# A change to a kernel

A Trainium2 kernel in raw Bass. Each change is traced through the code before it is run; then its result is given, and at the end why.

## The inputs

From the reference program:

~~~python
D_MODEL = 1024
BATCH = 1
SEQ = 512
DEPTH = 2
DEC_BATCH = 8
DEC_SEQ = 4
PAST_LEN = 4096
PAGE_SIZE = 128
N_MIXERS = 2
N_A = (DEPTH + 1) // 2
N_B = DEPTH // 2
H_A = 8
DV_A = D_MODEL // H_A
DK_A = DV_A // 2
CHUNK_A = 64
IN_A = 2 * H_A * DK_A + 2 * D_MODEL + 2 * H_A
CONV_W = 3
D_FF = 4 * D_MODEL
N_MOD = 6
EPS = 1e-6
kernel_name = "mlstm_shortconv_hybrid_step"
_drawn_inputs = setup_inputs
def setup_inputs(seed: int = 0) -> dict:
    key = jax.random.key(seed)
    ks = jax.random.split(key, 24)
    def nrm(k, shape, s):
        return jax.random.normal(k, shape, jnp.float32) * s
    d = D_MODEL
    return {
        "x_prompt": nrm(ks[0], (BATCH, SEQ, d), 1.0),
        "x_sample": nrm(ks[1], (DEC_BATCH, DEC_SEQ, d), 1.0),
        "c_prompt": nrm(ks[2], (BATCH, d), 1.0),
        "c_sample": nrm(ks[3], (DEC_BATCH, d), 1.0),
        "state_mlstm_C": nrm(ks[4], (N_A, DEC_BATCH, H_A, DK_A, DV_A), DK_A ** -0.5),
        "state_mlstm_n": nrm(ks[5], (N_A, DEC_BATCH, H_A, DK_A), DK_A ** -0.5),
        "state_mlstm_m": nrm(ks[6], (N_A, DEC_BATCH, H_A), 1.0),
        "state_conv": nrm(ks[7], (N_B, DEC_BATCH, CONV_W - 1, d), 1.0),
        "ada_w": nrm(ks[8], (DEPTH, d, N_MOD * d), d ** -0.5),
        "ada_b": nrm(ks[9], (DEPTH, N_MOD * d), 0.02),
        "norm_g": 1.0 + nrm(ks[10], (DEPTH, 2, d), 0.02),
        "final_norm_g": 1.0 + nrm(ks[11], (d,), 0.02),
        "mlstm_w_in": nrm(ks[12], (N_A, d, IN_A), d ** -0.5),
        "mlstm_b_gates": jnp.concatenate([nrm(ks[13], (N_A, H_A), 0.1),
                                          3.0 + nrm(ks[14], (N_A, H_A), 0.1)], axis=-1),
        "mlstm_head_g": 1.0 + nrm(ks[15], (N_A, d), 0.02),
        "mlstm_w_out": nrm(ks[16], (N_A, d, d), d ** -0.5),
        "conv_w_in": nrm(ks[17], (N_B, d, 3 * d), d ** -0.5),
        "conv_w": nrm(ks[18], (N_B, CONV_W, d), CONV_W ** -0.5),
        "conv_w_out": nrm(ks[19], (N_B, d, d), d ** -0.5),
        "mlp_w_up": nrm(ks[20], (DEPTH, d, D_FF), d ** -0.5),
        "mlp_w_down": nrm(ks[21], (DEPTH, D_FF, d), D_FF ** -0.5),
    }
def setup_inputs(seed=0):
    import zlib
    import numpy as np
    out = dict(_drawn_inputs(seed))
    spreads = {}
    factors = {'final_norm_g': 2.752, 'mlstm_head_g': 6.181}
    for name, (base, spread) in spreads.items():
        noise = np.random.default_rng([zlib.crc32(name.encode()), seed]).standard_normal(out[name].shape)
        drawn = base * np.exp(spread * noise) if base else spread * noise
        out[name] = __import__('jax').numpy.asarray(drawn.astype(out[name].dtype))
    for name, factor in factors.items():
        out[name] = (out[name] * factor).astype(out[name].dtype)
    return out
~~~

## The kernel

This version passes the check below. Parts that the changes do not touch are left out, as marked.

~~~python
import concourse.bass as bass
from concourse import mybir
from contextlib import ExitStack
F32 = mybir.dt.float32
F32R = mybir.dt.float32r
ALU = mybir.AluOpType
ACT = mybir.ActivationFunctionType
AX = mybir.AxisListType
P = 128
D = 1024
KT = D // P
SEQ, SB, ST = 512, 8, 4
PH, SH = SEQ // 2, SB * ST // 2
HALF = PH + SH
TOK = 2 * HALF
NS = SB * ST
NSEQ = 1 + SB
H, DK, DV = 8, 64, 128
DVA = DV + 1
NJ = SEQ // P
# ... lines 21 to 26 left out
SLOTS, RAWS, ADAS, LEAD = 4, 2, 2, 3
NMOD = 6
# ... lines 29 to 35 left out
LAST_COL = HALF + PH - 1
T_QK, T_V, T_O, T_WOUT, T_MLP0, T_MLP0L, T_MLP0_LAST = 0, 8, 16, 24, 32, 48, 80
T_CG, T_XT, T_BG, T_COUT, T_MLP1, T_MLP1_LAST, T_END = 96, 104, 112, 120, 128, 176, 192
G_QK, G_V, G_O, G_WOUT, G_MLP0, G_MLP0L, G_MLP0_LAST = 0, 8, 16, 24, 32, 48, 80
G_CG, G_XT, G_BG, G_COUT, G_MLP1, G_MLP1_LAST = 96, 104, 112, 120, 128, 176
# ... lines 41 to 48 stand in the diff
X_NORM0, X_Y, X_NORM1, X_NORM2, X_NORM3 = 0, 8, 16, 24, 32
FAST = (T_MLP0L, T_MLP0L + 16, T_MLP0_LAST, T_MLP1 + 16, T_MLP1 + 32, T_MLP1_LAST)
FAST0 = 3
T_RAW4 = T_MLP0L
SQUARE_AT = {3: (0,), 4: (1, 2), 5: (3,), 6: (4,), 7: (5, 6)}
# ... lines 54 to 75 left out
        self.engine, self.sem, self.n = engine, sem, 0
    def link(self, ins):
        ins.then_inc(self.sem, 1)
        self.n += 1
        self.engine.wait_ge(self.sem, self.n)
def halves(ap):
    return ap.rearrange("p (h c) -> p h c", h=2)
def prompt(ap):
    return halves(ap)[:, :, 0:PH]
def sample(ap):
    return halves(ap)[:, :, PH:HALF]
# ... lines 87 to 90 left out
def build_program(nc, ins, outs):
    ctx = ExitStack()
    with ctx:
        base = (nc.sbuf_base + 63) // 64 * 64
        mark = {"at": base}
        def sb(name, shape, dt=F32, at=None):
            n = 4
            for s in shape[1:]:
                n *= s
            n = (n + 31) // 32 * 32
            if at is None:
                at = mark["at"]
                mark["at"] += n
            return nc.alloc_sbuf_tensor_at(name, shape, dt, offset=at)
# ... lines 105 to 110 left out
        ROW = TOK * 4
        at_x = region(KT * ROW)
        xT = sb("xT", [P, KT, TOK], at=at_x)
# ... lines 114 to 120 left out
        num_s = sb("num_s", [P, H // 4, DVA], at=at_s + 4096)
        qe = sb("qe", [P, H // 2, NS], at=at_s + 4096 + NUMB)
        Cfin = sb("Cfin", [P, H // 2, DVA], at=at_s + 4608 + NUMB)
        assert 4608 + 2 * SEQ * 4 + 3 * NUMB + 4 * (H // 2) * DVA <= KT * ROW
# ... lines 125 to 131 stand in the diff
        Hh = sb("Hh", [P, KT, TOK], F32R, at=at_h)
# ... lines 133 to 138 stand in the diff
        qs = sb("qs", [P, H // 2, NS], at=at_t)
        ks = sb("ks", [P, H // 2, NS], at=at_t + 512)
        tok = sb("tok", [P, 3, NJ, H], at=at_t + 1024)
        yrow = sb("yrow", [P, NJ, D], at=at_X)
        yrow_s = sb("yrow_s", [NS, D], at=at_X + NJ * D * 4)
        raw = sb("raw", [P, RAWS, KT, P])
        aring = sb("aring", [P, ADAS, 2, QW])
# ... lines 146 to 149 left out
        early0 = sb("early0", [P, 8, 2, QW], at=at_w)
        modT = sb("modT", [P, 2 * NMOD, KT, NSEQ])
        gain = sb("gain", [P, KT, NSEQ])
        par0 = sb("par0", [P, P])
# ... lines 154 to 156 left out
        cpad = sb("cpad", [P, KT, GW])
        at_row = region(D * 4)
        adaT = sb("adaT", [P, KT, GW], at=at_row)
# ... lines 160 to 179 left out
        samp = sb("samp", [P, KT, NS], at=at_n)
        acc = sb("acc", [P, TOK], at=at_n + ROW)
        xr = sb("xr", [P, TOK], at=at_n + 2 * ROW)
        hb = [sb(f"hb{i}", [P, TOK], at=at_n + (3 + i) * ROW) for i in range(2)]
# ... lines 184 to 195 left out
        at_f = region(2 * 4 * ROW + KT * ROW + NJ * H * DK * 4)
        qT = sb("qT", [P, H // 2, SEQ], at=at_f)
        kT = sb("kT", [P, H // 2, SEQ], at=at_f + 8192)
        Yh = sb("Yh", [P, KT, TOK], F32R, at=at_f)
# ... lines 200 to 205 stand in the diff
        rows = [rows_all[:, i, :] for i in range(6)]
        erow = sb("erow", [H, SEQ - P], at=at_f + 14 * ROW)
        gw = 8 * 40 * 4
        graw = sb("graw", [P, KT, 40], at=at_f + 14 * ROW)
        gh = sb("gh", [P, KT, 40], F32R, at=at_f + 14 * ROW + gw)
        gl = sb("gl", [P, KT, 40], F32R, at=at_f + 14 * ROW + 2 * gw)
# ... lines 212 to 226 left out
        XN = (None, (Yh, Yl), (Xh, Xl), (Xh, Xl))
# ... lines 228 to 243 left out
        B = ctx.enter_context(nc.psum_tensor("B", [P, 4, 512], F32))
        B4, B5, B7, B6 = [B[:, i, :] for i in range(4)]
        rstd = B[:, 1:3, 0:HALF]
        SUMS = 500
        ada_out = B4[:, 0:KT * GW]
        def ada_tile(a):
            if a >= QUADS * KT and a % 4 == 3:
                return free_l[:, 0:4, HALF:HALF + QW // 2].rearrange("p (r h) c -> p r h c", h=2)
            if a >= QUADS * KT:
                return aring2[:, a % 4]
            if a >= RING * KT:
# ... lines 255 to 261 stand in the diff
        edec = nc.dram_tensor("edec", [H, SEQ - P], F32, kind="Internal").ap()
        negm = nc.dram_tensor("negm", [H, SEQ], F32, kind="Internal").ap()
        s_raw = [sem(f"raw_in{i}") for i in range(RAWS)]
        s_early = [sem(f"early_in{i}") for i in range(ADA_RING)]
        s_ada = [sem(f"ada_in{i}") for i in range(ADAS)]
        s_ada2 = [sem(f"ada_late_in{i}") for i in range(4)]
        s_bat = sem("ada_batch_in")
        s_au = sem("ada_tile_used")
# ... lines 270 to 275 left out
        s_tr = sem("ada_turned")
        s_mod = sem("mod_ready")
        s_kx = sem("x_operand")
        s_hh = sem("norm_h")
        s_hhi = sem("norm_hi")
# ... lines 281 to 284 left out
        s_root = sem("rms_spread")
        s_sm, s_smh = sem("norm_sample"), sem("norm_sample_hi")
        s_acc = sem("squares_summed")
        s_v, s_a, s_p = sem("vector_chain"), sem("scalar_chain"), sem("gpsimd_chain")
        s_xin = [sem(f"x_in{i}") for i in range(NJ + 1)]
        s_xsq, s_hx = sem("x_squared"), sem("norm_0_full")
# ... lines 291 to 294 left out
        s_xt, s_xe, s_xst, s_xse = sem("x_turned"), sem("x_stored"), sem("xs_turned"), sem("xs_stored")
# ... lines 296 to 329 left out
        s_gn, s_xph, s_xp, s_xps, s_sc = sem("gain_ready"), sem("raw_x_high"), sem("raw_x"), sem("raw_x_samples"), sem("first_tiles_scaled")
# ... lines 331 to 370 left out
        def ada_fetch(queue, a):
            n, quad, k = ADA_ORDER[a // KT], a // 4 % 2, 2 * (a % 4)
            src = ins["ada_w"][n // NMOD].rearrange("(k p) n -> p k n", p=P)
            c = n % NMOD * D + QW * quad
            if a >= QUADS * KT and a % 4 == 3:
                for r in range(2):
                    queue.dma_start(ada_tile(a)[:, r], src[:, k + r, c:c + QW].rearrange("p (h c) -> p h c", h=2))\
                        .then_inc(s_ada2[3], 16)
                return
            queue.dma_start(ada_tile(a), src[:, k:k + 2, c:c + QW])\
                .then_inc(s_ada2[a % 4] if a >= QUADS * KT else s_ada2[a % ADAS] if a >= RING * KT else s_bat if a >= BATCH * KT else s_ada[a % ADAS] if a >= ADA_RING else s_early[a], 16)
        @block.sync
        def _(sp):
# ... lines 384 to 395 left out
            nc.sync.dma_start(crow[0:1, :], ins["c_prompt"]).then_inc(s_cin, 16)
            nc.sync.dma_start(crow[1:NSEQ, :], ins["c_sample"]).then_inc(s_cin, 16)
            for a in range(2):
                ada_fetch(nc.sync, a)
# ... lines 400 to 408 stand in the diff
            unit(T_V, w_in, D, order=range(3))
            nc.sync.dma_start(nrow[0:SB * H // 2, :], ins["state_mlstm_n"][0].rearrange("b (a h) d -> (b a) (h d)", h=2)).then_inc(s_nin, 16)
            def state_rows(c, a):
                return c.rearrange("b (a h) d e -> a (h d) b e", h=2)[a]
            sp.wait_ge(s_kx, X_NORM0 + KT)
# ... lines 414 to 424 left out
            for part in range(2):
                for k in range(4 * part, 4 * part + 4):
                    nc.sync.dma_start(xT[:, k, :], xspill[:, k * TOK:(k + 1) * TOK]).then_inc(s_back[part], 16)
# ... lines 428 to 470 left out
        def _(act):
            chain = Count(act, s_a)
            def hi(t, j=None, per=0):
                if t >= T_END:
                    return
                if fast_of(t) is not None:
                    hi_group(fast_of(t)[1], 0, t - fast_of(t)[1])
                    return
                raw_wait(act, t)
                if t >= SLOTS and fast_of(t - SLOTS) is not None:
                    v, u = fast_of(t - SLOTS)
                    act.wait_ge(s_pu, NP * (PAIRS * v + 3) + min(2 * (t - u - KT) + 2, NP))
                elif t >= SLOTS:
                    act.wait_ge(s_used, at(t - SLOTS + 1, j, per))
                else:
                    act.wait_ge(s_au, 8)
                nc.scalar.activation(wh[:, t % SLOTS], raw_of(t), ACT.Copy).then_inc(s_hi, 1)
# ... lines 488 to 562 left out
            def to_own(func):
                def evac(t, g, j, per_t, per_g):
# ... lines 565 to 571 left out
                    nc.scalar.activation(halves(dst[:, :]), slot(g), func).then_inc(s_ev, 1)
                return evac
            def to_v(t, g, j, per_t, per_g):
# ... lines 575 to 577 left out
                nc.scalar.activation(halves(stage[g % 2][:, :]), slot(g), ACT.Copy).then_inc(s_ev, 1)
            def to_qk(t, g, j, per_t, per_g):
# ... lines 580 to 582 left out
                nc.scalar.activation(dst_s[:, m % 4, :].rearrange("p (h c) -> p h c", h=2), slot(g)[:, :, PH:HALF], ACT.Copy).then_inc(s_dr, 1)
                nc.scalar.activation(dst[:, m % 4, :].rearrange("p (h c) -> p h c", h=2), slot(g)[:, :, 0:PH], ACT.Copy).then_inc(s_ev, 1)
            def to_u(t, g, j, per_t, per_g):
# ... lines 586 to 590 left out
                nc.scalar.activation(
                    u[:, m, 2 + SEQ:UROW].rearrange("p (h b t) -> p h b t", h=2, t=2 + ST)[:, :, :, 2:2 + ST],
                    ps[:, :, PH:HALF].rearrange("p h (b t) -> p h b t", t=ST), ACT.Copy).then_inc(s_ev, 1)
            def ada_next(k):
                act.wait_ge(s_au, 2 * (k + 1))
                for a in range(2 * (k + 1), min(2 * (k + 2), BATCH * KT)):
                    ada_fetch(nc.scalar, a)
            def ring_next(k):
                if k == 4 * RING - 1:
                    act.wait_ge(s_cud, 1)
                act.wait_ge(s_au, 2 * (k + 1))
                for a in range(2 * (k + 1), 2 * (k + 2)):
                    ada_fetch(nc.scalar, a)
            def quad_next(n, q):
                act.wait_ge(s_au, KT * n + 4 * q)
                for a in range(KT * n + 4 * q, KT * n + 4 * q + 4):
                    ada_fetch(nc.scalar, a)
            def batch_next(n, i):
                act.wait_ge(s_used, done(T_MLP0 + FIRST))
# ... lines 610 to 616 stand in the diff
            def first_unit(n, t0, g0, layer, which, finish, evac, after={}, ada=None, squares=None):
                raw_hi(n, KT - 1)
                hi(t0 + LEAD)
                norm_hi(n, layer, which, (0,))
                finish(n, 0, g0)
# ... lines 622 to 641 left out
            def first_square(v, g0, m):
                act.wait_ge(s_ev, done(g0 + m + 1))
# ... lines 644 to 651 left out
            def first_relu(n, o, g):
# ... lines 653 to 655 left out
                nc.scalar.activation(sample(s), sample(s), ACT.Relu).then_inc(s_ev, 1)
            def first_u(n, o, g):
# ... lines 658 to 660 left out
                nc.scalar.activation(u[:, o, 2 + SEQ:UROW].rearrange("p (h b t) -> p h b t", h=2, t=2 + ST)[:, :, :, 2:2 + ST],
                                     sample4(s), ACT.Copy).then_inc(s_ev, 1)
# ... lines 663 to 675 left out
            def mixed(t0, g0, n, evac, j=None, per_t=0, per_g=0, per_n=0, after={}, ada_after=ADA_AFTER, raws=None):
                for m in range(KT):
                    t = t0 + m
                    if t != T_QK and m != 1:
                        hi(t + LEAD, j, per_t)
                    if m == 0:
                        hi(t + 1 + LEAD, j, per_t)
                    if evac is not None:
                        evac(t, g0 + m, j, per_t, per_g)
                    if m in after:
                        after[m]()
                    if raws is not None and m:
# ... lines 688 to 713 stand in the diff
                    if k == 0:
                        samples()
            pin = [(parrow0[0:96, :], ins["ada_b"].rearrange("l (a p) -> (l a) p", p=P)),
                   (parrow0[96:128, :], ins["norm_g"].rearrange("l w (a p) -> (l w a) p", p=P)),
# ... lines 718 to 723 left out
            nc.scalar.activation(cexp[:, :, :], B5[:, 0:KT * NSEQ].rearrange("p (k c) -> p k c", k=KT), ACT.Exp,
                                 scale=-1.0).then_inc(s_silu, 1)
# ... lines 726 to 732 left out
                last.then_inc(s_xsq, 1)
            for k in range(KT):
                act.wait_ge(s_xt, k + 1)
                nc.scalar.activation(prompt(xT[:, k, :]), G[:, k % 4, :].rearrange("p (h c) -> p h c", h=2),
# ... lines 737 to 744 stand in the diff
            chain.link(nc.scalar.activation(rows[1][:, :], rows[0][:, :], ACT.Exp, scale=-1.0))
            nc.scalar.activation(rows[2][:, :], rows[1][:, :], ACT.Ln, bias=1.0).then_inc(s_ra, 1)
            def rows_prompt():
                act.wait_ge(s_rv, 2)
# ... lines 749 to 757 left out
            def rows_sample():
                act.wait_ge(s_rv, 3)
                nc.scalar.activation(sample(rows[1][:, :]), sample(rows[1][:, :]), ACT.Exp)
                nc.scalar.activation(sample(rows[2][:, :]), sample(rows[2][:, :]), ACT.Exp).then_inc(s_ra, 1)
            def query_decays(a):
# ... lines 763 to 766 left out
                else:
                    act.wait_ge(s_em, 16)
                    act.wait_ge(s_kx, X_NORM0 + KT)
                for h2 in range(2):
                    h = 2 * a + h2
                    nc.scalar.dma_start(qdec[a % 2][DK * h2:DK * (h2 + 1), :], edec[h:h + 1, :].broadcast_to((DK, SEQ - P))).then_inc(s_qin[a % 2], 16)
            def maxima_out():
# ... lines 774 to 777 left out
                for hf in range(2):
                    nc.scalar.dma_start(outs[8][0, 4 * hf:4 * hf + 4].rearrange("b h -> h b"),
                                        sample4(rows[0][:, :])[:, hf, :, ST - 1]).then_inc(s_bo, 16)
            def rows_out():
                nc.scalar.dma_start(negm.rearrange("h (a c) -> h a c", a=2), prompt(rows[4][:, :])).then_inc(s_nm, 16)
# ... lines 783 to 902 left out
            for j in range(2):
                scale = rms[:, 1, j:j + 1]
# ... lines 905 to 907 left out
        def _(pool):
# ... lines 909 to 935 left out
            gates = ins["mlstm_w_in"][0].rearrange("(k p) n -> p k n", p=P)[:, :, 3 * D:3 * D + 2 * H]
# ... lines 937 to 1018 left out
        def _(dve):
# ... lines 1020 to 1048 left out
            def residual(gate, stats_before=None):
                def drain(m, g, j, per):
# ... lines 1051 to 1061 left out
                    V.tensor_tensor(sample(xT[:, m, :]), sample(xT[:, m, :]),
                                    small_s[:, :].rearrange("p (h c) -> p h c", h=2), ALU.add).then_inc(s_dr, 1)
# ... lines 1064 to 1067 left out
            def squares(m, n):
                if m == 0:
                    dve.wait_ge(s_kx, (X_NORM0, X_NORM1, X_NORM2, X_NORM3)[n - 1] + KT)
# ... lines 1071 to 1078 left out
            def unit(g0, drain, j=None, per=0):
                for m in range(KT):
                    drain(m, g0 + m, j, per)
            def combine(n):
                dve.wait_ge(s_au, KT * (n + 1))
                if n:
                    dve.wait_ge(s_mod, n)
                V.transpose(adaT[:, :, :].rearrange("p m s -> p (m s)"), ada_out).then_inc(s_tr, 1)
                dve.wait_ge(s_tr, n + 1)
                d = ADA_ORDER[n]
                V.tensor_tensor(modT[:, d, :, :], adaT[:, :, 0:NSEQ],
                                par0[:, d * KT:(d + 1) * KT].unsqueeze(2).broadcast_to((P, KT, NSEQ)), ALU.add).then_inc(s_mod, 1)
            def norm_diag(n):
                dve.wait_ge(s_sum, n)
                V.tensor_scalar(rms[:, 0, :], B6[:, SUMS:SUMS + NJ + 1], 1.0 / D, EPS, ALU.mult, ALU.add).then_inc(s_stat, 1)
                spread_diag(n)
            def spread_diag(n):
                dve.wait_ge(s_rms, n + 1)
                V.tensor_tensor(diag[:, :, :], ident[:, :].unsqueeze(1).broadcast_to((P, NJ + 1, P)),
                                rms[:, 1, :].unsqueeze(2).broadcast_to((P, NJ + 1, P)), ALU.mult).then_inc(s_diag, 1)
            seq_cols = lambda t: t[:, :, 1:NSEQ].unsqueeze(3).broadcast_to((P, KT, SB, ST))
            samples_of = lambda t: t[:, :, :].rearrange("p k (h c) -> p k h c", h=2)[:, :, :, PH:HALF]
            X_OF = (X_NORM0, X_NORM1, X_NORM2, X_NORM3)
# ... lines 1102 to 1123 stand in the diff
                sh = layer * NMOD + 3 * which
                dve.wait_ge(s_mod, (0, 5, 12, 12)[n])
                hi_, lo_ = [t[:, :, :].rearrange("p k (h c) -> p k h c", h=2) for t in XP[n]]
                c1 = HALF + SB // 2
                for cols, src in ((slice(HALF, c1), modT[:, sh, :, 1:NSEQ].rearrange("p k (h b) -> p k h b", h=2)),
# ... lines 1129 to 1131 left out
            def raw_samples(n, k0, k1):
# ... lines 1133 to 1136 left out
                V.tensor_tensor(lo_, packed[:, k0:k1], hi_.bitcast(F32), ALU.subtract).then_inc(s_xps, 1)
# ... lines 1138 to 1151 left out
            def scale_first(n, o, t0, g0):
                g = g0 + o
                dve.wait_ge(s_used, done(t0 + o + 1))
# ... lines 1155 to 1158 left out
                V.tensor_tensor(sample4(s), sample4(s),
                                ps[:, :, HALF:HALF + SB // 2].unsqueeze(3).broadcast_to((P, 2, SB // 2, ST)), ALU.add).then_inc(s_sc, 1)
            def norm_apply(n, layer, which, t0, g0):
                sh = layer * NMOD + 3 * which
                xh, xl = XN[n]
                norm_diag(n)
                dve.wait_ge(s_root, n + 1)
                chain.link(V.tensor_copy(halves(xr[:, :]), rstd))
                def scaled(k):
                    if k >= 2:
                        dve.wait_ge(s_kx, X_OF[n] + k - 1)
                    V.scalar_tensor_tensor(prompt(hb[k % 2][:, :]), prompt(xT[:, k, :]), gain[:, k, 0:1],
                                           prompt(xr[:, :]), ALU.mult, ALU.mult).then_inc(s_hh, 1)
                scaled(0)
                chain.link(V.tensor_tensor(packed, packed, sample(xr[:, :]).unsqueeze(1).broadcast_to((P, KT, 2, SH)), ALU.mult))
                V.tensor_tensor(by_seq, by_seq, seq_cols(modT[:, sh]), ALU.add).then_inc(s_sm, 1)
# ... lines 1175 to 1181 stand in the diff
                    dve.wait_ge(s_hhi, KT * n + k + 1)
                    V.scalar_tensor_tensor(prompt(xl[:, k, :]), prompt(hb[k % 2][:, :]), modT[:, sh, k, 0:1],
                                           prompt(xh[:, k, :].bitcast(F32)), ALU.add, ALU.subtract).then_inc(s_kx, 1)
                    if k == 0:
# ... lines 1186 to 1188 left out
            def weight_sums(u, p):
# ... lines 1190 to 1198 left out
                V.tensor_tensor(wsum[:, 0, :], r2[:, 0, :], r2[:, 1, :], ALU.add).then_inc(s_v, 1)
                chain.n += 1
                chain.link(V.tensor_tensor(wsum[:, 3, :], r1[:, 0, :], r2[:, 0, :], ALU.add))
                V.tensor_tensor(wsum[:, 1, :], wsum[:, 0, :], r1[:, 0, :], ALU.add).then_inc(s_ws, 1)
                dve.wait_ge(s_ws, 2 * n + 1)
                V.tensor_tensor(wsum[:, 2, :], wsum[:, 1, :], r1[:, 1, :], ALU.add).then_inc(s_ws, 1)
            def lo_group(u, p, i):
# ... lines 1206 to 1208 left out
                V.tensor_tensor(wl8[:, b0:b1, :], src, wh8[:, b0:b1, :].bitcast(F32), ALU.subtract).then_inc(s_wlo, 1)
            def add_part(u, p, c, i, j):
# ... lines 1211 to 1215 left out
                V.tensor_tensor(comb[p % 2][:, c, :], G[:, BANKS[p][i], 0:HALF], part[FAST.index(u) // FAST0][:, j, :], ALU.add).then_inc(s_cadd, 1)
            def h_low(u, p):
# ... lines 1218 to 1220 left out
                V.tensor_tensor(lo_, comb[p % 2][:, :, :].rearrange("p (a h) c -> p a (h c)", h=2), hi_.bitcast(F32), ALU.subtract).then_inc(s_hfl, 1)
# ... lines 1222 to 1245 left out
            def x_sums(n, i, xh, xl):
# ... lines 1247 to 1260 left out
                V.scalar_tensor_tensor(tsum[:, 3, :], tsum[:, 1, :], -1.0, b21, ALU.mult, ALU.subtract).then_inc(s_tf, 1)
            def x_sums_low(n, i):
                dve.wait_ge(s_thi, PAIRS * n + i + 1)
                V.tensor_tensor(Tl[n][:, i], tsum[:, :, :], Th[n][:, i].bitcast(F32), ALU.subtract).then_inc(s_tlo, 1)
# ... lines 1265 to 1271 left out
            V.tensor_copy(par0[:, :], B7[:, 0:P])
            V.tensor_copy(par1[:, :], B7[:, P:P + 40]).then_inc(s_ptd, 1)
            dve.wait_ge(s_ptd, 1)
            dve.wait_ge(s_xsq, NJ + 1)
            V.tensor_scalar(rms[:, 0, :], rms[:, 1, :], 1.0 / D, EPS, ALU.mult, ALU.add).then_inc(s_stat, 1)
# ... lines 1277 to 1308 stand in the diff
            lf = sqb[0:H, :]
            for hf, bank in enumerate((B5, B7)):
                cols = slice(hf * HALF, (hf + 1) * HALF)
                V.tensor_scalar(R[3][:, cols], bank[0:H, 0:HALF], bgate[0:H, :], None, ALU.add)
                V.tensor_scalar(R[4][:, cols], bank[32:32 + H, 0:HALF], bgate[32:32 + H, :], None, ALU.add)
# ... lines 1314 to 1337 left out
            V.tensor_tensor(S4[2], S4[4], spread(m0), ALU.add).then_inc(s_rv, 1)
            dve.wait_ge(s_kx, X_NORM0 + KT)
            V.memset(vtok[:, :, :, DV:DVA], 1.0)
            dve.wait_ge(s_ra, 3)
            V.tensor_copy(srows[:, :, :].rearrange("p r (h c) -> p r h c", h=2),
                          rows_all[:, 1:6, :].rearrange("p r (h c) -> p r h c", h=2)[:, :, :, PH:HALF]).then_inc(s_pk, 1)
# ... lines 1344 to 1612 left out
            for j, bank in ((2, B4), (3, B5)):
                scale = rms[:, 1, j:j + 1]
# ... lines 1615 to 1620 left out
        def _(pe):
            mm = nc.tensor.matmul
# ... lines 1623 to 1646 left out
            def pair_steps(t, g, xh, xl, width, order, free, ready, between=None):
                for k, o in order:
                    if k == 0:
                        split_wait(pe, t + o, None, 0)
                        free(o)
                    if o == 0:
                        ready(k)
                    s, q = (t + o) % SLOTS, 2 * ((g + o) % 2)
                    first, final = k == 0, k == KT - 1
                    for w, x, st, en in ((wh, xh, first, False), (wh, xl, False, False), (wl, xh, False, final)):
                        for hf in range(2):
                            last = mm(G[:, q + hf, 0:width], w[:, s, k, :], x[:, k, hf * width:(hf + 1) * width],
                                      start=st, stop=en)
                    if final:
                        last.then_inc(s_used, 1)
                    if between is not None:
                        between(k, o)
            def slots_drained(g):
                def free(o):
                    if g + o >= 2:
                        pe.wait_ge(s_ev, done(g + o - 1))
                return free
            def tile_pair(t, g, xh, xl, j, per_t, per_g, ready):
                pair_steps(t, g, xh, xl, HALF, IN_STEP, slots_drained(g), ready)
# ... lines 1671 to 1754 left out
            def fast_down(u, t, g, xh, xl):
                v = FAST.index(u)
                for pos, o in lagging(4):
# ... lines 1758 to 1768 left out
                    for w, x, st, en in ((wh, xh, pos == 0, False), (wh, xl, False, False), (wl, xh, False, pos == KT - 1)):
                        for hf in range(2):
                            last = mm(G[:, q + hf, 0:HALF], w[:, s, k, :], x[:, k, hf * HALF:(hf + 1) * HALF], start=st, stop=en)
                    if pos == KT - 1:
# ... lines 1773 to 1780 stand in the diff
                    elif a >= QUADS * KT:
                        uses = 2 * (n - QUADS) + a // 4 % 2 + (KT // ADAS if a % 4 < ADAS else 0)
                        pe.wait_ge(s_ada2[a % 4], (32 if a % 4 == 3 else 16) * (uses + 1))
                    elif a >= RING * KT:
                        pe.wait_ge(s_ada2[a % ADAS], 16 * ((a - RING * KT) // ADAS + 1))
                    elif a >= BATCH * KT:
                        pe.wait_ge(s_bat, 16 * KT)
                    else:
                        pe.wait_ge(s_ada[a % ADAS], 16 * ((a - ADA_RING) // ADAS + 1))
                    for r in range(2):
                        kk = 2 * (a % 4) + r
                        for g in range(GROUPS):
                            if a >= QUADS * KT and a % 4 == 3:
# ... lines 1794 to 1800 stand in the diff
                for k in range(4 * n, 4 * n + 4):
                    ada_pair(k)
            def unit(t0, g0, xh, xl, j=None, per_t=0, per_g=0, ready=None):
# ... lines 1804 to 1814 stand in the diff
                            post(m)
                    if m in ada_after:
                        ada_pair(4 * n + ada_after[m])
            def stats(n):
                pe.wait_ge(s_acc, n)
                pe.wait_ge(s_mod, (1, 5, 12, 12, 12)[n])
# ... lines 1821 to 1823 left out
            def spread(n):
# ... lines 1825 to 1829 left out
                last.then_inc(s_root, 1)
            def x_ready(x0):
                return lambda k: pe.wait_ge(s_kx, x0 + k + 1)
            def drained(g0, j=None, per=0):
                return lambda k: pe.wait_ge(s_dr, at(g0 + k + 1, j, per))
# ... lines 1835 to 1849 left out
            for k in range(KT):
                if k >= 4:
                    pe.wait_ge(s_xe, k - 3)
                if k == 5:
                    pe.wait_ge(s_ptd, 1)
                    pe.wait_ge(s_diag, 1)
                    for jt in range(NJ):
                        mm((B5, B7)[jt // 2][:, jt % 2 * P:(jt % 2 + 1) * P], ones[:, :], diag[:, jt, :], start=True, stop=True)
                    for hf, bank in enumerate((B5, B7)):
                        last = mm(bank[:, PH:HALF], ones[:, :], diag[:, NJ, hf * SH:(hf + 1) * SH], start=True, stop=True)
                    last.then_inc(s_root, 1)
# ... lines 1861 to 1867 stand in the diff
            def gates(k):
                pe.wait_ge(s_kx, X_NORM0 + k + 1)
                for w, x, st, en in ((gh, Xh, k == 0, False), (gh, Xl, False, False), (gl, Xh, False, k == KT - 1)):
                    for hf, bank in enumerate((B5, B7)):
# ... lines 1872 to 1879 stand in the diff
                    pe.wait_ge(s_rv, 3)
                    for i, r in enumerate((3, 1, 5)):
                        for jt in range(NJ):
# ... lines 1883 to 1889 stand in the diff
                for jt in range(NJ):
                    last = turn((B7, B4)[n % 2][:, jt * P:(jt + 1) * P], kT[:, n, jt * P:(jt + 1) * P], P)
                return last
            def before_heads(k):
                if k == 1:
                    pe.wait_ge(s_ttd, 1)
                    pe.wait_ge(s_ev, done(G_QK + KT))
                    pe.wait_ge(s_mod, 3)
# ... lines 1898 to 1933 left out
            def head(h):
                a, pr = h // 2, slice(DK * (h % 2), DK * (h % 2) + DK)
                def between(k):
# ... lines 1937 to 2005 left out
            def gate_steps(m):
                def between(k):
# ... lines 2008 to 2022 left out
            def state_products(m):
                def between(k):
# ... lines 2025 to 2044 left out
            def turn_n(m):
                def between(k):
# ... lines 2047 to 2139 left out
~~~

## The check

Each version is built for the chip and then run in the instruction-level simulator with its race detector on. The run must end, and the outputs must be finite and agree with the reference within bounds. A version can fail by a data race, a semaphore race, a deadlock, NaN or inf, wrong values, a read of memory that it has not written, or a refusal by the build. The simulator fills memory that was never written with NaN and refuses most reads of bytes that still belong to an earlier tile.

## Change 1, to the kernel above

~~~diff
--- before.py
+++ after.py
@@ -41,8 +41,9 @@
 ADA_AFTER = {1: 0, 3: 1, 5: 2, 6: 3}
 ADA_AFTER_O = {2: 0, 4: 1, 5: 2, 6: 3}
 ADA_AFTER_W = {2: 0, 3: 1, 4: 2, 5: 3}
-ADA_ORDER = (0, 1, 2, 4, 3, *range(5, 2 * NMOD))
+ADA_ORDER = (1, 0, 2, 4, 3, *range(5, 2 * NMOD))
 ADA_RING = 16
+EARLY = (0, 1, 2, 3, 8, 9, 10, 11, 4, 5, 6, 7, 12, 13, 14, 15)
 BATCH = 5
 GROUPS, GW, QW = 4, 32, 512
 ADA_END = 2 * NMOD * KT
@@ -125,7 +126,7 @@
         at_X = mark["at"]
         Xh = sb("Xh", [P, KT, TOK], F32R)
         Xl = sb("Xl", [P, KT, TOK], F32R)
-        early1 = sb("early1", [P, 8, 2, QW], at=at_X)
+        early_x = [sb(f"early_x{i}", [P, 2, 2, QW], at=at_X + (8 * i + 4) * ROW) for i in range(2)]
         batch = sb("batch", [P, KT, 2, QW], at=at_X)
         assert 8 * D * 4 <= 2 * KT * ROW
         at_h = region(2 * KT * ROW)
@@ -133,6 +134,7 @@
         Hl = sb("Hl", [P, KT, TOK], F32R, at=at_h + KT * ROW)
         xin = sb("xin", [P, NJ + 1, D], at=at_h)
         xn = sb("xn", [P, KT, TOK], at=at_h)
+        early_h = sb("early_h", [P, 3, 2, QW], at=at_h + (NJ + 1) * D * 4)
         vtok = sb("vtok", [P, NJ, H, DVA], at=at_h)
         C0 = sb("C0", [P, SB, H // 2, DVA], at=at_h + NJ * H * DVA * 4)
         at_t = at_h + (NJ + SB // 2) * H * DVA * 4
@@ -200,6 +202,7 @@
         hsT = sb("hsT", [P, KT, TOK], at=at_f + 8 * ROW)
         Yl = sb("Yl", [P, KT, TOK], F32R, at=at_f + 8 * ROW)
         ktok = sb("ktok", [P, NJ, H * DK], at=at_f + 16 * ROW)
+        early_f = sb("early_f", [P, 2, QW], at=at_f + 16 * ROW)
         kam = [sb(f"kam{i}", [NS, SB, P], at=at_f + 16 * ROW + i * SB * P * 4) for i in range(2)]
         vtok_s = sb("vtok_s", [NS, H, DVA])
         rows_all = sb("rows_all", [H, 6, TOK], at=at_f + 8 * ROW)
@@ -255,7 +258,13 @@
                 return aring2[:, a % ADAS]
             if a >= BATCH * KT:
                 return batch[:, a % KT]
-            return aring[:, a % ADAS] if a >= ADA_RING else (early0 if a < 8 else early1)[:, a % 8]
+            if a >= ADA_RING:
+                return aring[:, a % ADAS]
+            if a % KT < 4:
+                return early0[:, a // KT * 4 + a % 4]
+            if a < KT:
+                return early_x[a // 2 % 2][:, a % 2]
+            return early_h[:, a - 12] if a < ADA_RING - 1 else early_f[:, :, :]
         def slot(g):
             return G[:, 2 * (g % 2):2 * (g % 2) + 2, 0:HALF]
         xspill = nc.dram_tensor("xspill", [P, KT * TOK], F32, kind="Internal").ap()
@@ -400,9 +409,11 @@
             for j in range(NJ):
                 nc.sync.dma_start(xin[:, j, :], ins["x_prompt"][0, j * P:(j + 1) * P, :]).then_inc(s_xin[j], 16)
             nc.sync.dma_start(xin[0:NS, NJ, :], ins["x_sample"].rearrange("b t n -> (b t) n")).then_inc(s_xin[NJ], 16)
-            for a in range(2, ADA_RING):
+            for a in EARLY[2:8]:
                 ada_fetch(nc.sync, a)
             unit(T_QK, w_in, 0, order=range(RAWS))
+            for a in EARLY[8:]:
+                ada_fetch(nc.sync, a)
             for a in range(ADA_RING, ADA_RING + ADAS):
                 ada_fetch(nc.sync, a)
             unit(T_QK, w_in, 0, order=range(RAWS, KT))
@@ -610,7 +621,7 @@
                 for a in range(KT * n + 2 * i, KT * n + 2 * i + 2):
                     ada_fetch(nc.scalar, a)
             def raw_hi(n, k):
-                act.wait_ge(s_gn, n + 1)
+                act.wait_ge(s_gn, n)
                 act.wait_ge(s_dr, done((0, G_WOUT, G_MLP0_LAST + 8, G_COUT)[n] + k + 1))
                 nc.scalar.activation(prompt(XP[n][0][:, k, :]), prompt(xT[:, k, :]), ACT.Identity, scale=gain[:, k, 0:1])\
                     .then_inc(s_xph, 1)
@@ -688,26 +699,29 @@
                         raw_hi(raws, m - 1)
                     if m in ada_after:
                         ada_next(4 * n + ada_after[m])
+            def first_norm_hi(q):
+                ks = slice(4 * q, 4 * q + 4)
+                act.wait_ge(s_sm, q + 1)
+                for k in range(4 * q, 4 * q + 4):
+                    full = dict(bias=modT[:, 0, k, 0:1], scale=gain[:, k, 0:1])
+                    nc.scalar.activation(prompt(Xh[:, k, :]), prompt(xn[:, k, :]), ACT.Identity, **full).then_inc(s_hhi, 1)
+                    if k % 4 == 0:
+                        nc.scalar.activation(Xh[:, ks, :].rearrange("p k (h c) -> p k h c", h=2)[:, :, :, PH:HALF],
+                                             samp[:, ks, :].rearrange("p k (h c) -> p k h c", h=2), ACT.Copy).then_inc(s_smh, 1)
+                    if k % 2:
+                        if k >= 2:
+                            act.wait_ge(s_kx, X_NORM0 + k - 1)
+                        nc.scalar.activation(prompt(hb[1][:, :]), prompt(xn[:, k, :]), ACT.Identity, **full).then_inc(s_hx, 1)
+                        if q == 0:
+                            hi(k // 2)
             def norm_hi(n, layer, which, ks=range(KT)):
-                xh = Xh if n == 0 else XN[n][0]
+                xh = XN[n][0]
                 def samples():
-                    act.wait_ge(s_sm, n + 1)
+                    act.wait_ge(s_sm, n + 2)
                     nc.scalar.activation(xh[:, :, :].rearrange("p k (h c) -> p k h c", h=2)[:, :, :, PH:HALF],
                                          samp[:, :, :].rearrange("p k (h c) -> p k h c", h=2), ACT.Copy).then_inc(s_smh, 1)
                 sh = layer * NMOD + 3 * which
-                if n == 0:
-                    samples()
                 for k in ks:
-                    if n == 0:
-                        if k in (2, 4, 6):
-                            hi(k // 2 - 1)
-                        full = dict(bias=modT[:, sh, k, 0:1], scale=gain[:, k, 0:1])
-                        nc.scalar.activation(prompt(Xh[:, k, :]), prompt(xn[:, k, :]), ACT.Identity, **full).then_inc(s_hhi, 1)
-                        if k % 2:
-                            if k >= 2:
-                                act.wait_ge(s_kx, X_NORM0 + k - 1)
-                            nc.scalar.activation(prompt(hb[1][:, :]), prompt(xn[:, k, :]), ACT.Identity, **full).then_inc(s_hx, 1)
-                        continue
                     act.wait_ge(s_hh, KT * (n - 1) + k + 1)
                     nc.scalar.activation(prompt(xh[:, k, :]), prompt(hb[k % 2][:, :]), ACT.Identity,
                                          bias=modT[:, sh, k, 0:1]).then_inc(s_hhi, 1)
@@ -737,8 +751,9 @@
                                      ACT.Copy).then_inc(s_xe, 1)
             act.wait_ge(s_gin, 80)
             nc.scalar.activation(gh[:, :, :], graw[:, :, :], ACT.Copy).then_inc(s_gs, 1)
-            act.wait_ge(s_au, ADA_RING)
-            norm_hi(0, 0, 0)
+            first_norm_hi(0)
+            first_norm_hi(1)
+            hi(2)
             hi(3)
             nc.scalar.dma_start(xspill, xT[:, :, :].rearrange("p k c -> p (k c)")).then_inc(s_spill, 16)
             act.wait_ge(s_rv, 1)
@@ -1102,22 +1117,56 @@
             def norm_gain(n, layer, which):
                 sc = layer * NMOD + 3 * which + 1
                 dve.wait_ge(s_mod, (2, 4, 12, 12)[n])
-                if n >= 1:
-                    dve.wait_ge(s_kx, X_OF[n - 1] + KT)
+                dve.wait_ge(s_kx, X_OF[n - 1] + KT)
                 chain.link(V.tensor_scalar(gain[:, :, :], modT[:, sc, :, :], 1.0, None, ALU.add))
                 gcol = 96 + (layer * 2 + which) * KT
                 V.tensor_tensor(gain[:, :, :], gain[:, :, :],
                                 par0[:, gcol:gcol + KT].unsqueeze(2).broadcast_to((P, KT, NSEQ)), ALU.mult).then_inc(s_gn, 1)
-                dve.wait_ge(s_gn, n + 1)
-            def norm_samples(n, layer, which):
-                sh = layer * NMOD + 3 * which
-                by_seq = samp[:, :, :].rearrange("p k (b t) -> p k b t", t=ST)
-                chain.link(V.tensor_tensor(by_seq, by_seq, seq_cols(gain), ALU.mult))
-                V.tensor_tensor(by_seq, by_seq, seq_cols(modT[:, sh]), ALU.add).then_inc(s_sm, 1)
-            def norm_samples_lo(n):
-                dve.wait_ge(s_smh, n + 1)
-                V.tensor_tensor(samples_of(Xl), samp[:, :, :].rearrange("p k (h c) -> p k h c", h=2),
-                                samples_of(Xh).bitcast(F32), ALU.subtract)
+                dve.wait_ge(s_gn, n)
+            def first_mod(n, q):
+                d, ks = ADA_ORDER[n], slice(4 * q, 4 * q + 4)
+                dve.wait_ge(s_au, 8 * q + 4 * n + 4)
+                turned = V.transpose(adaT[:, 4 * n:4 * n + 4, :].rearrange("p m s -> p (m s)"),
+                                     (B4, B6)[n][:, P * q:P * (q + 1)])
+                if q:
+                    turned.then_inc(s_tr, 1)
+                    dve.wait_ge(s_tr, n + 1)
+                else:
+                    chain.link(turned)
+                added = V.tensor_tensor(modT[:, d, ks, :], adaT[:, 4 * n:4 * n + 4, 0:NSEQ],
+                                        par0[:, d * KT + 4 * q:d * KT + 4 * q + 4].unsqueeze(2).broadcast_to((P, 4, NSEQ)), ALU.add)
+                if q:
+                    added.then_inc(s_mod, 1)
+                    dve.wait_ge(s_mod, n + 1)
+                else:
+                    chain.link(added)
+            def first_norm(q):
+                ks, gcol = slice(4 * q, 4 * q + 4), 96 + 4 * q
+                half = samp[:, ks, :].rearrange("p k (b t) -> p k b t", t=ST)
+                first_mod(0, q)
+                chain.link(V.tensor_scalar(gain[:, ks, :], modT[:, 1, ks, :], 1.0, None, ALU.add))
+                chain.link(V.tensor_tensor(gain[:, ks, :], gain[:, ks, :],
+                                           par0[:, gcol:gcol + 4].unsqueeze(2).broadcast_to((P, 4, NSEQ)), ALU.mult))
+                chain.link(V.tensor_tensor(half, half, seq_cols(gain)[:, ks], ALU.mult))
+                first_mod(1, q)
+                V.tensor_tensor(half, half, seq_cols(modT[:, 0])[:, ks], ALU.add).then_inc(s_sm, 1)
+            def first_norm_low(q):
+                ks = slice(4 * q, 4 * q + 4)
+                for k in range(4 * q, 4 * q + 4):
+                    if k % 2 == 0:
+                        if k >= 2:
+                            dve.wait_ge(s_kx, X_NORM0 + k - 1)
+                        chain.link(V.tensor_scalar(prompt(hb[0][:, :]), prompt(xn[:, k, :]), gain[:, k, 0:1],
+                                                   modT[:, 0, k, 0:1], ALU.mult, ALU.add))
+                    if k % 4 == 0:
+                        dve.wait_ge(s_smh, q + 1)
+                        V.tensor_tensor(samples_of(Xl)[:, ks], samp[:, ks, :].rearrange("p k (h c) -> p k h c", h=2),
+                                        samples_of(Xh)[:, ks].bitcast(F32), ALU.subtract)
+                    if k % 2:
+                        dve.wait_ge(s_hx, k // 2 + 1)
+                    dve.wait_ge(s_hhi, k + 1)
+                    V.tensor_tensor(prompt(Xl[:, k, :]), prompt(hb[k % 2][:, :]), prompt(Xh[:, k, :].bitcast(F32)),
+                                    ALU.subtract).then_inc(s_kx, 1)
             packed = samp[:, :, :].rearrange("p k (h c) -> p k h c", h=2)
             by_seq = samp[:, :, :].rearrange("p k (b t) -> p k b t", t=ST)
             def raw_shifts(n, layer, which):
@@ -1175,7 +1224,7 @@
                 scale_first(n, 0, t0, g0)
                 for k in range(KT):
                     if k == 0:
-                        dve.wait_ge(s_smh, n + 1)
+                        dve.wait_ge(s_smh, n + 2)
                         V.tensor_tensor(samples_of(xl), packed, samples_of(xh).bitcast(F32), ALU.subtract)
                     elif k + 1 < KT:
                         scaled(k + 1)
@@ -1277,32 +1326,25 @@
             dve.wait_ge(s_xst, 1)
             V.tensor_copy(samples_of(xT), B6[:, 0:KT * NS].rearrange("p (k h c) -> p k h c", k=KT, h=2)).then_inc(s_xse, 1)
             spread_diag(0)
+            dve.wait_ge(s_root, 1)
+            dve.wait_ge(s_xse, 1)
+            chain.link(V.tensor_copy(halves(xr[:, :]), rstd))
+            def scaled_x(ks):
+                for k in ks:
+                    dve.wait_ge(s_xe, k + 1)
+                    last = V.tensor_tensor(prompt(xn[:, k, :]), prompt(xT[:, k, :]), prompt(xr[:, :]), ALU.mult)
+                chain.link(last)
+            dve.wait_ge(s_xt, KT)
+            chain.link(V.tensor_tensor(samp[:, :, :].rearrange("p k (h c) -> p k h c", h=2), samples_of(xT),
+                                       sample(xr[:, :]).unsqueeze(1).broadcast_to((P, KT, 2, SH)), ALU.mult))
+            scaled_x(range(4))
             dve.wait_ge(s_gs, 1)
             V.tensor_tensor(gl[:, :, :], graw[:, :, :], gh[:, :, :].bitcast(F32), ALU.subtract).then_inc(s_gs, 1)
-            dve.wait_ge(s_root, 1)
-            dve.wait_ge(s_xt, KT)
-            dve.wait_ge(s_xse, 1)
-            for k in range(KT):
-                dve.wait_ge(s_xe, k + 1)
-                V.tensor_tensor(prompt(xn[:, k, :]), prompt(xT[:, k, :]), rstd[:, :, 0:PH], ALU.mult)
-            chain.link(V.tensor_tensor(samp[:, :, :].rearrange("p k (h c) -> p k h c", h=2), samples_of(xT),
-                                       rstd[:, :, PH:HALF].unsqueeze(1).broadcast_to((P, KT, 2, SH)), ALU.mult))
-            combine(0)
-            combine(1)
-            norm_gain(0, 0, 0)
-            norm_samples(0, 0, 0)
-            norm_samples_lo(0)
-            for k in range(KT):
-                if k % 2:
-                    dve.wait_ge(s_hx, k // 2 + 1)
-                else:
-                    if k >= 2:
-                        dve.wait_ge(s_kx, X_NORM0 + k - 1)
-                    chain.link(V.tensor_scalar(prompt(hb[0][:, :]), prompt(xn[:, k, :]), gain[:, k, 0:1],
-                                               modT[:, 0, k, 0:1], ALU.mult, ALU.add))
-                dve.wait_ge(s_hhi, k + 1)
-                V.tensor_tensor(prompt(Xl[:, k, :]), prompt(hb[k % 2][:, :]), prompt(Xh[:, k, :].bitcast(F32)),
-                                ALU.subtract).then_inc(s_kx, 1)
+            first_norm(0)
+            first_norm_low(0)
+            scaled_x(range(4, KT))
+            first_norm(1)
+            first_norm_low(1)
             dve.wait_ge(s_gp, 1)
             dve.wait_ge(s_gin, 80)
             R = [r[:, :] for r in rows]
@@ -1773,8 +1815,9 @@
                         last.then_inc(s_used, 1)
             def ada_pair(k):
                 n, quad = k // 4, k // 2 % 2
-                if k % 4 == 0 and n:
+                if k % 4 == 0 and n >= 2:
                     pe.wait_ge(s_tr, n)
+                out = B6 if n == 1 else ada_out
                 for a in (2 * k, 2 * k + 1):
                     if a < ADA_RING:
                         pe.wait_ge(s_early[a], 16)
@@ -1794,7 +1837,7 @@
                                 columns = ada_tile(a)[:, r].rearrange("p h (t g c) -> p g h t c", t=2, g=GROUPS)[:, g]
                             else:
                                 columns = ada_tile(a)[:, r, :].rearrange("p (t g c) -> p g t c", t=GROUPS, g=GROUPS)[:, g]
-                            last = mm(ada_out[GW * g:GW * (g + 1), P * quad:P * (quad + 1)], cpad[:, kk, :], columns,
+                            last = mm(out[GW * g:GW * (g + 1), P * quad:P * (quad + 1)], cpad[:, kk, :], columns,
                                       start=(kk == 0), stop=(kk == KT - 1), tile_position=(0, GW * g))
                     last.then_inc(s_au, 1)
             def ada_batch(n):
@@ -1804,11 +1847,11 @@
                 tile_pair(t0, g0, xh, xl, j, per_t, per_g, ready)
                 for m in range(2, KT):
                     tile(t0 + m, g0 + m, xh, xl, j, per_t, per_g)
-            def mixed(t0, g0, n, xh, xl, ready, j=None, per_t=0, per_g=0, per_n=0, post=None, between=None, ada_after=ADA_AFTER):
+            def mixed(t0, g0, n, xh, xl, ready, j=None, per_t=0, per_g=0, per_n=0, post=None, between=None, ada_after=ADA_AFTER, pair=tile_pair):
                 for m in range(KT):
                     t = t0 + m
                     if m == 0 and ready is not None:
-                        tile_pair(t, g0, xh, xl, j, per_t, per_g, ready)
+                        pair(t, g0, xh, xl, j, per_t, per_g, ready)
                     if m > 1 or ready is None:
                         tile(t, g0 + m, xh, xl, j, per_t, per_g, None if between is None else between(m))
                         if post is not None:
@@ -1861,7 +1904,9 @@
                 for jt in range(NJ):
                     last = turn(G[:, k % 4, jt * P:(jt + 1) * P], xin[:, jt, k * P:(k + 1) * P], P)
                 last.then_inc(s_xt, 1)
-            for k in range(1, 8):
+            ada_pair(1)
+            pe.wait_ge(s_xse, 1)
+            for k in (4, 5):
                 ada_pair(k)
             pe.wait_ge(s_gs, 2)
             pe.wait_ge(s_xe, KT)
@@ -1872,8 +1917,19 @@
                         last = mm(bank[0:40, 0:HALF], w[:, k, :], x[:, k, hf * HALF:(hf + 1) * HALF], start=st, stop=en)
                 if k == KT - 1:
                     last.then_inc(s_gp, 1)
-            gates(0)
-            gates(1)
+            for k in range(4):
+                gates(k)
+            ada_pair(2)
+            ada_pair(3)
+            def head_pair(t, g, xh, xl, j, per_t, per_g, ready):
+                def steps(k, o):
+                    if (k, o) == (3, 0):
+                        ada_pair(6)
+                        ada_pair(7)
+                    if k >= 4 and o == 1:
+                        gates(k)
+                order = (*((k, o) for o in range(2) for k in range(4)), *((k, o) for k in range(4, KT) for o in range(2)))
+                pair_steps(t, g, xh, xl, HALF, order, slots_drained(g), ready, steps)
             def post_k(m):
                 if m == KT - 1:
                     pe.wait_ge(s_ra, 3)
@@ -1883,7 +1939,7 @@
                             c = (i * NJ + jt) * H
                             last = turn(B7[:, c:c + H], rows[r][:, col(jt * P):col(jt * P) + P], H)
                     last.then_inc(s_tt, 1)
-            mixed(T_QK, G_QK, 2, Xh, Xl, None, post=post_k, between=lambda m: (lambda k: gates(k + 2) if m == 0 and k + 2 < KT else None))
+            mixed(T_QK, G_QK, 2, Xh, Xl, x_ready(X_NORM0), post=post_k, pair=head_pair)
             def turn_keys(n):
                 if n >= 2:
                     pe.wait_ge(s_ktd, n - 1)
~~~

### Trace

1. The hunks, in diff order.
 - `ADA_ORDER` swaps its first two entries, so modulation 1 (scale) comes before 0 (shift). `EARLY` gives a new fetch order.
 - `early1` (8 tiles at `at_X`) is replaced by `early_x[0..1]`, `early_h` and `early_f`, with matching `ada_tile` indexing.
 - SP queue: early fetches are split around the first `unit(T_QK...)`.
 - `raw_hi`: `s_gn` wait drops from n+1 to n.
 - ACT: `first_norm_hi(q)` replaces `norm_hi` for n=0; `samples` waits `s_sm` n+2; the `s_au` ≥ 16 wait is removed.
 - DVE: `norm_gain` is now n≥1 only; `first_mod`, `first_norm` and `first_norm_low` are new; `s_smh` wait becomes n+2; `xr` holds a copy of `rstd`.
 - PE: `ada_pair` writes B6 for n=1; the pair order becomes 1, 4, 5, gates 0-3, 2, 3, then 6, 7 inside `head_pair`; `mixed` takes `pair`.

2. Early tile addresses. ROW = TOK*4 with TOK = 544, so ROW = 2176 B. A tile is 2*512*4 = 4096 B. `early_x0` starts at at_X+4*ROW = 8704 and ends at 16896; Xh rows 4..7 span 8704..17408. `early_x1` starts at at_X+12*ROW = 26112 and ends at 34304; Xl rows 4..7 span 26112..34816. Both lie inside rows 4..7. The mapping: a=4,5 gives `early_x[0]`, a=6,7 gives `early_x[1]`; a=0..3 gives early0[0..3]; a=8..11 gives early0[4..7]; a=12,13,14 gives `early_h[0..2]`; a=15 gives `early_f`. All sixteen are distinct.

3. Who overwrites Xh/Xl rows 4..7? `first_norm_hi(1)` waits `s_sm` ≥ 2, which follows `first_mod(1,1)` with `s_au` ≥ 16. `s_au` counts tiles; at 16 every early tile has been read. With q=0, ACT writes Xh rows 0..3 (8704 B), clear of `early_x0`, and DVE writes Xl rows 0..3, ending at 8*ROW+4*ROW = 26112, clear of `early_x1`. This closes.

4. `early_h` starts at at_h+(NJ+1)*4096 = 20480 and ends at 32768. `xin` ends at exactly 20480. `xn` spans 0..17408. vtok takes 4*8*129*4 = 16512 B, then C0 8*4*129*4 = 16512 up to 33024, overlapping `early_h`. C0's load is on SP or another queue after `sp.wait_ge(s_kx, X_NORM0 + KT)`, or in omitted lines. `s_kx` = 8 implies `first_norm(1)` is past, hence `s_au` ≥ 16. Hl rows begin at 17408 and are a later operand. `qs`, `ks` start beyond 33024-ish minus half of C0: at_t = at_h+(4+4)*8*129*4 = 33024, beyond 32768. The old kernel's region held nothing there before, and `xin` loads do not reach it.

5. `early_f` is at at_f+16*ROW = 34816, to 38912. `graw` starts at 14*ROW = 30464; gw = 1280, so `gl` ends at 30464+3840 = 34304, below 34816. `rows_all` starts at 8*ROW and is 6*ROW long, ending at 14*ROW. `erow` is 384*4 = 1536 from 14*ROW, ending at 32000. `ktok` and `kam` start at 16*ROW and follow the keys; ktok needs T_QK outputs and `s_kt`, after pairs 6, 7 on PE, and their operands need `s_kx` 8. `at_f` region size is 2*4*ROW+KT*ROW+NJ*H*DK*4 = 16*ROW+8192, so the tile fits. Does `hsT` at 8*ROW..16*ROW touch it? It ends at 34816, so no.

6. Fetch order against waits. Before `unit`, SP issues EARLY[2:8] = 2,3,8,9,10,11, after 0,1. The rest are 4,5,6,7,12,13,14,15. Each has its own `s_early[a]`. `unit(T_QK, order=range(RAWS))` fills the first two raw slots, which need no consumer. Next, a=16,17 into `aring`, likewise free. Then `order=range(RAWS, KT)` blocks on `s_lo`, which the Pool split posts after ACT's `hi(0)`, now at k=1. No early tile waits behind it.

7. PE pair order and `s_au`. `ada_pair(0)` is presumably before (omitted lines; the old loop began at 1). Pair k reads a=2k,2k+1. Pairs 0,1: a=0..3, n=0, quad 0. Pairs 4,5: a=8..11, n=1, quad 0. `s_au` is 4, then 8. Pairs 2,3: a=4..7, quad 1 of n=0, to 12. Pairs 6,7: a=12..15, to 16. `first_mod(n,q)` waits 8q+4n+4: (0,0)=4, (1,0)=8, (0,1)=12, (1,1)=16. These match. The columns written are P*quad, read as P*q, also matching.
 The order for the modT index: n=0 is d=1 (scale), n=1 is d=0 (shift). `first_norm` computes gain from modT[:,1] after `first_mod(0,q)` and adds modT[:,0] after `first_mod(1,q)`. The values agree with the reference form.
 Is the transpose layout right? Old: one transpose of [128, 256] into adaT [P, 8*32]. New: [128,128] into four 32-wide blocks. A 32x32 block transpose keeps column blocks independent, so quad q yields m=4q..4q+3. It writes adaT rows 4n..4n+3, and modT takes `ks`. This closes.

8. PSUM banks. B order: B4=0, B5=1, B7=2, B6=3. n=1 uses B6 columns 0..255. B6 held the sample turn; PE waits `s_xse` ≥ 1 before pairs 4,5, and the increment follows DVE's copy out. Bank concurrency: first_mod(0,0) reads B4 at `s_au`=4; PE at that time is on pairs 4,5 in B6. But first_mod(0,0) runs while PE may reach pairs 2,3, which write B4, quadrants all. Before them PE runs `s_gs` ≥ 2 and gates(0..3). gates(0) waits `s_kx` ≥ 1, after `first_norm_low(0)`, which follows both first_mod(.,0) reads by chain waits. So B4 is not read while written. Pairs 6,7 write B6 at (3,0) of `head_pair`; first_mod(1,0) has finished. first_mod(0,1) reads B4 after 12, while PE writes G, then B6. Pair 8 (n=2) writes B4 with `s_tr` ≥ 2; tr is 2 after the q=1 second transpose. Good. first_mod(1,1) reads B6 at 16; PE then runs only G, B5/B7 gates.
 B5/B7 hold `rstd`. gates(0) start=True overwrites them; reads are now `xr` copies. The copy is linked before `scaled_x`. The `xr` copy waits `s_root` ≥ 1. gates(0) needs `s_kx` ≥ 1, so ordered. The second half uses `xr`, not PSUM. This closes the hazard behind the new copy. `xr` and `samp` are in the at_n area, and hb are apart (rows 2,3,4).

9. Deadlock. gates(k) for k<4 need `s_kx` ≥ 4, produced by `first_norm_low(0)`. k=1 waits `s_hx` 1; ACT's hi(0) then follows k=1, with `raw_wait` on SP loads and `else: act.wait_ge(s_au, 8)`. `s_au` 8 comes before the gates. hi(1) is after k=3, and `hi(2)`, `hi(3)` follow `first_norm_hi(1)`. `first_norm_hi(1)` waits `s_sm` ≥ 2, hence `s_au` ≥ 16, hence pairs 6,7, hence `head_pair` steps: o=0 and o=1 with k 0..3 come first in `order`. The `between` call at (3,0) needs only tile 0, so pairs 6,7 precede o=1. Tile 0 needs wh and wl slot 0. hi(0) is ACT; wl comes from the omitted Pool block. `split_wait(pe, t, None, 0)` needs that. Its Pool tile split presumably waits `s_hi` only.

 Is `s_kx` ≥ 4 possible on ACT side? `first_norm_hi(0)` at k=3 waits X_NORM0+2, given by DVE k=0,1. Fine.
 Does wh (or wl) slot 0 alias an early tile? `early0` is at `at_w`, 8 tiles of 4096 = 32768 B. wh is 4 slots of 8*128*4 = 4096, so 16384 B, and wl another 16384. hi(0) previously waited `s_au` ≥ 8, when early0 held a=0..7, all read. Now early0 holds a=0..3 and 8..11; these are the first eight tiles, pairs 0,1,4,5, so `s_au` ≥ 8 still covers them.

10. `s_smh`, `s_sm` counts: two each from the first norm, then n+2 = 3 for n=1. `s_gn`: first norm posts none; n=1 posts 1, waited n=1. Other waits in omitted lines on `s_gn` or `s_sm` cannot be checked. `s_hhi` counts 8, unchanged; `s_mod` is 1 then 2. `stats` waits are by number unchanged. `norm_gain(1)` waits `s_mod` 4: ADA_ORDER positions 2,3 are unchanged.

11. Same-engine hazards. `modT` q=0 writes are linked. In `first_norm(q)` for q=1, `s_tr` and `s_mod` waits stand in. The last sample add posts `s_sm`; DVE next waits `s_smh` q+1, behind ACT's `s_sm` wait. ACT reads gain/modT in q=0: written before `s_sm` with waits. hb[1] WAR at k=5: `s_kx` ≥ 4. hb[0] at k=4: waits 3. adaT rewritten at q=1: q=0 reads were linked. `xn` second half is written by DVE over xin's area after `s_xt` ≥ 8; `xn` rows 4..7 end at 17408, below `early_h`. ACT's `xn` read at q=1 follows the linked `scaled_x`.

12. gates order in B5/B7: start at k=0, stop at k=7, with `between` at (4..7, o=1), k=7 posts `s_gp`. The G matmuls between go to other banks. G slots 0..3: `slots_drained(0)` needs nothing for g+o<2, yet G held the x turns; `s_xe` ≥ KT was waited. The gates' `gl` is covered by `s_gs` 2. ACT's spill DMA of xT now follows `hi(3)` as before.

13. Weighing. No fault surfaced. The riskiest access is pair 2's overwrite of B4 after first_mod(0,0), closed by `pe.wait_ge(s_kx, X_NORM0 + k + 1)` in `gates`. Residual risk lies in the unprinted Pool block, which could wait on a changed count. The forecast is a pass.

Verdict before the run: it passes the check (chance of passing: 77 in 100).

### Result

The version passed the check. It also gave the right result on a Trainium2 chip.

## Why change 1 passed

A near version failed with a data race:

~~~text
PsumBankConflict: PSUM bank conflict (core 0): DVE READ(B) and the earlier PE WRITE(B) both use PSUM bank 4, partitions 0-31, and nothing orders them: the earlier instruction is PE instruction #117 and engine DVE is only synchronized with PE instructions through #88.
Prior Instruction I-5859 :  PE Matmult out=[dt.float32@B_set+256:[[2048, 32], [1, 128]]] in=[dt.float32@early0_82_set+7680:[[8192, 128], [128, 4], [1, 32]], dt.float32@cpad_89_set+224:[[256, 128], [1, 32]]] start_tensor_calc=False stop_tensor_calc=True tile_size=(128, 32) tile_position=(0, 0) 
[cut]
~~~

From that version to this one:

~~~diff
--- before.py
+++ after.py
@@ -1128,5 +1128,5 @@
                 dve.wait_ge(s_au, 8 * q + 4 * n + 4)
                 turned = V.transpose(adaT[:, 4 * n:4 * n + 4, :].rearrange("p m s -> p (m s)"),
-                                     B4[:, 2 * P * n + P * q:2 * P * n + P * (q + 1)])
+                                     (B4, B6)[n][:, P * q:P * (q + 1)])
                 if q:
                     turned.then_inc(s_tr, 1)
@@ -1818,5 +1818,5 @@
                 if k % 4 == 0 and n >= 2:
                     pe.wait_ge(s_tr, n)
-                out = B4[:, 2 * P:4 * P] if n == 1 else ada_out
+                out = B6 if n == 1 else ada_out
                 for a in (2 * k, 2 * k + 1):
                     if a < ADA_RING:
@@ -1905,5 +1905,7 @@
                     last = turn(G[:, k % 4, jt * P:(jt + 1) * P], xin[:, jt, k * P:(k + 1) * P], P)
                 last.then_inc(s_xt, 1)
-            for k in (1, 4, 5):
+            ada_pair(1)
+            pe.wait_ge(s_xse, 1)
+            for k in (4, 5):
                 ada_pair(k)
             pe.wait_ge(s_gs, 2)
~~~

The place where it could most easily break is the overlap between DVE's first transpose and PE's next tiles. `first_mod(0, 0)` reads B4 once `s_au` reaches 4, that is after pairs 0 and 1. PE does not stop there: it goes on to pairs 4 and 5, which belong to n = 1. Here `out = B6 if n == 1 else ada_out` sends them to another bank, and `pe.wait_ge(s_xse, 1)` holds them until DVE has copied the sample turn out of B6.

The near version put n = 1 in `B4[:, 2 * P:4 * P]`. Its message shows a PE write at `B_set+256` from `early0_82_set+7680` with `cpad_89_set+224`. That is tile index 7 of early0 (a = 11), row 1, kk = 7: the last contraction row of pair 5. The DVE side is an unordered read of the same bank, likely the transpose in `first_mod(0, 0)`. The columns were disjoint, which does not help: the message and the Trainium skill's PSUM page both set the rule per bank and 32-partition quadrant.

Later B4 writes, pairs 2 and 3, come after `gates(0)`, whose `s_kx` wait follows both q = 0 transposes. Pairs 6 and 7 write B6 after `first_mod(1, 0)`. The chip run was also right.

The trace in hindsight. The forecast was right. Step 8 decided it: it set DVE's B4 read at `s_au` = 4 against pairs 4 and 5 in B6 and named the `s_xse` wait. Step 13 called pair 2's later write to B4 the riskiest. That is a real risk and is closed, but the near version failed on the pair 4/5 overlap.



Some steps leaned on left-out lines: step 4 on where C0 is loaded, step 6 on what the raw fetches wait for, step 7 on `ada_pair(0)`, step 9 on the Pool split and the wh/wl addresses, and step 10 on other `s_sm` and `s_gn` waits. The passing run found no fault in any of them.

To carry over. When a change lets PE start a second result while DVE still drains the first, check that the two lie in different PSUM banks, since disjoint columns of one bank and quadrant still conflict. Then check that the new bank's former contents have been read before PE writes it.
